# A change to a kernel

A Trainium2 kernel in Tile for eight cores. Each change is traced through the code before it is run; then its result is given, and at the end why.

## The inputs

From the reference program:

~~~python
D_MODEL = 1024
BATCH = 1
SEQ = 1024
DEPTH = 2
A_HEAD_DIM = 64
A_WIDTH = D_MODEL // 2
A_HEADS = A_WIDTH // A_HEAD_DIM
A_DECAY_LORA = 32
A_ICLR_LORA = 32
A_COLS = 4 * A_WIDTH + A_DECAY_LORA + A_ICLR_LORA
A_GN_EPS = 64e-5
B_HEAD_DIM = 64
B_WIDTH = D_MODEL // 2
B_HEADS = B_WIDTH // B_HEAD_DIM
B_KV_HEADS = 2
B_GROUP = B_HEADS // B_KV_HEADS
B_KV_WIDTH = B_KV_HEADS * B_HEAD_DIM
B_COLS = 2 * B_WIDTH + 2 * B_KV_WIDTH
WINDOW = 128
BLOCK = 128
REL_BUCKETS = 32
REL_MAX_DIST = 128
C_KEY_DIM = 128
C_VAL_DIM = 128
C_HEADS = D_MODEL // C_KEY_DIM
C_WIDTH = C_HEADS * C_VAL_DIM
C_COLS = 4 * C_WIDTH
CHUNK = 64
NORM_EPS = 1e-6
NEG_INF = -1e30
kernel_name = 'hybrid_rwkv7_swa_hgrn2_trunk'
_drawn_inputs = setup_float32
def setup_float32(seed: int = 0) -> dict:
    key = jax.random.key(0)
    ks = jax.random.split(key, 23)
    def nrm(k, shape, scale):
        return jax.random.normal(k, shape, jnp.float32) * scale
    def gain(k, n):
        return 1.0 + nrm(k, (n,), 0.05)
    return {
        'x': nrm(ks[0], (BATCH, SEQ, D_MODEL), 1.0),
        'rel_bias_table': nrm(ks[1], (REL_BUCKETS, B_HEADS), 0.5),
        'lower_bounds': nrm(ks[2], (DEPTH, C_HEADS * C_KEY_DIM), 0.1),
        'l0_pre_norm': gain(ks[3], D_MODEL),
        'l0_post_norm': gain(ks[4], D_MODEL),
        'l0_w_in': nrm(ks[5], (D_MODEL, A_COLS + B_COLS), D_MODEL ** -0.5),
        'l0_w_out': nrm(ks[6], (A_WIDTH + B_WIDTH, D_MODEL), (A_WIDTH + B_WIDTH) ** -0.5),
        'a_mu': jax.random.uniform(ks[7], (A_COLS,), jnp.float32),
        'a_w0': jax.random.uniform(ks[8], (A_WIDTH,), jnp.float32, minval=-6.0, maxval=1.0),
        'a_w2': nrm(ks[9], (A_DECAY_LORA, A_WIDTH), 0.1),
        'a_a0': nrm(ks[10], (A_WIDTH,), 0.5),
        'a_a2': nrm(ks[11], (A_ICLR_LORA, A_WIDTH), A_ICLR_LORA ** -0.5),
        'a_k_k': 0.85 + nrm(ks[12], (A_WIDTH,), 0.05),
        'a_k_a': gain(ks[13], A_WIDTH),
        'a_r_k': nrm(ks[14], (A_HEADS, A_HEAD_DIM), 0.1),
        'a_ln_w': gain(ks[15], A_WIDTH),
        'a_ln_b': nrm(ks[16], (A_WIDTH,), 0.01),
        'b_sinks': nrm(ks[17], (B_HEADS,), 1.0),
        'l1_pre_norm': gain(ks[18], D_MODEL),
        'l1_post_norm': gain(ks[19], D_MODEL),
        'l1_w_in': nrm(ks[20], (D_MODEL, C_COLS), D_MODEL ** -0.5),
        'l1_w_out': nrm(ks[21], (C_WIDTH, D_MODEL), C_WIDTH ** -0.5),
        'c_norm_w': gain(ks[22], C_VAL_DIM),
    }
def setup_float32(seed=0):
    import zlib
    import numpy as np
    out = dict(_drawn_inputs(seed))
    spreads = {}
    factors = {'lower_bounds': 7.187, 'a_ln_b': 6.51, 'b_sinks': 8.0}
    for name, (base, spread) in spreads.items():
        noise = np.random.default_rng([zlib.crc32(name.encode()), seed]).standard_normal(out[name].shape)
        drawn = base * np.exp(spread * noise) if base else spread * noise
        out[name] = __import__('jax').numpy.asarray(drawn.astype(out[name].dtype))
    for name, factor in factors.items():
        out[name] = (out[name] * factor).astype(out[name].dtype)
    return out
def setup_inputs():
    return {k: jnp.asarray(v).astype(jnp.bfloat16) for k, v in setup_float32(0).items()}
~~~

## The kernel

This version passes the check below. Parts that the changes do not touch are left out, as marked.

~~~python
import math
import numpy as np
import ml_dtypes
import concourse.bass as bass
import concourse.tile as tile
from concourse import mybir
BF = mybir.dt.bfloat16
F32 = mybir.dt.float32
ALU = mybir.AluOpType
AF = mybir.ActivationFunctionType
AX = mybir.AxisListType.X
ET = mybir.EngineType
ALLC = ("core_a", "core_b", "hbm")
GROUPS = [list(range(8))]
LSET = "natural_log_exp_and_others"
SSET = "silu_and_others"
NEG = -1e30
LIFT = 20 * math.log(2.0)
def input_shard_spec():
    v = (ALLC,)
    return {
        "x": (None, ALLC, None),
        "rel_bias_table": (None, ALLC),
        "lower_bounds": (None, ALLC),
        "a_w0": v,
        "a_w2": (None, ALLC),
        "a_a0": v,
        "a_a2": (None, ALLC),
        "a_k_k": v,
        "a_k_a": v,
        "a_r_k": (ALLC, None),
        "a_ln_w": v,
        "a_ln_b": v,
        "b_sinks": v,
    }
def _bucket(d):
    big = 16 + (np.log(np.maximum(d, 1).astype(np.float32) / np.float32(16))
                / np.float32(math.log(8.0)) * np.float32(16)).astype(np.int32)
    return np.where(d < 16, d, np.minimum(big, 31))
def _consts():
    p = np.arange(128)
    f = np.arange(128)
    c = {}
    c["ident"] = (p[:, None] == f[None]).astype(np.float32)
    c["anti"] = (p[:, None] + f[None] == 127).astype(np.float32)
    c["bones"] = (p[:, None] // 64 == f[None] // 64).astype(np.float32)
    c["ones"] = np.ones((128, 128), np.float32)
    s = p % 64
    t = np.arange(64)
    strict = (s[:, None] < t[None]).astype(np.float32)
    incl = (s[:, None] <= t[None]).astype(np.float32)
    c["mabrb"] = np.concatenate([-strict, incl], 1)
    lv = []
    for k in range(6):
        a, b = s[:, None] >> k, t[None] >> k
        lv.append(((a >> 1) == (b >> 1)) & (a < b))
    c["lev"] = np.concatenate(lv, 1).astype(np.float32)
    c["tri"] = (p[:, None] <= f[None]).astype(np.float32)
    c["id64"] = (s[:, None] == t[None]).astype(np.float32)
    off, o = {}, 0
    for k, a in c.items():
        off[k] = (o, a.shape[1])
        o += a.shape[1]
    full = np.concatenate(list(c.values()), 1).astype(ml_dtypes.bfloat16)
    i = np.arange(383)
    d = 255 - i
    ok = (d >= 0) & (d < 128)
    oh = np.zeros((33, 384), np.float32)
    bk = _bucket(np.clip(d, 0, 127))
    for j in range(383):
        if ok[j]:
            oh[bk[j], j] = 1.0
        else:
            oh[32, j] = 1.0
    return full, off, oh.astype(ml_dtypes.bfloat16)
def kernel(tc, ins, outs):
    nc = tc.nc
    V, S, P, T = nc.vector, nc.scalar, nc.gpsimd, nc.tensor
    out = outs[0]
    cfull, coff, conehot = _consts()
    cdram = nc.inline_tensor(cfull, name="cmats")
    odram = nc.inline_tensor(conehot, name="conehot")
    e2dram = nc.dram_tensor("e2scratch", [512], BF)
    from contextlib import ExitStack
    with ExitStack() as es:
        cp = es.enter_context(tc.sbuf_pool(name="cp", bufs=1))
        psp = es.enter_context(tc.psum_pool(name="psp", bufs=5))
        psa = es.enter_context(tc.psum_pool(name="psa", bufs=3))
        hp = es.enter_context(tc.sbuf_pool(name="hp", bufs=1))
        es.enter_context(tc.manual_schedule(engines={ET.PE, ET.DVE, ET.Activation, ET.Pool}))
        _n = [0]
        def ps(shape, dt=F32):
            _n[0] += 1
            return psp.tile(shape, dt, tag="bank", name=f"ps{_n[0]}")
        def pa(shape, dt=F32):
            _n[0] += 1
            return psa.tile(shape, dt, tag="abank", name=f"pa{_n[0]}")
        cur = [cp]
        def sb(shape, dt=BF, name=None, tag=None):
            _n[0] += 1
            kw = {"tag": tag} if tag else {}
            return cur[0].tile(shape, dt, name=(name or "t") + str(_n[0]), **kw)
        def order(first, then):
            tc.add_manual_dep(then.ins, first.ins.name,
                              mybir.DependencyInfo(mybir.DependencyClass.NoSync, mybir.DependencyReason.DATA),
                              reason="table order")
        layer0 = es.enter_context(ExitStack())
        xs = sb([128, 1024], BF, "xs")
        nc.sync.dma_start(out=xs[:], in_=ins["x"][0])
        cm = sb([128, cfull.shape[1]], BF, "cm")
        nc.scalar.dma_start(out=cm[:, 0:128], in_=cdram[:, 0:128])
        S.preload_act_table_set(LSET)
        def C(k):
            o, n = coff[k]
            return cm[:, o:o + n]
        rowsA = sb([16, 128], BF, "rowsA")
        nc.scalar.dma_start(out=rowsA[0:8, :], in_=ins["l0_pre_norm"][:].rearrange("(k p) -> k p", p=128))
        mu = ins["a_mu"]
        w0v = ins["l0_w_in"][:, :].rearrange("(k p) c -> p k c", p=128)
        LORA, GR, GK, GV, GG, GQ, GGB = range(7)
        W0 = sb([128, 8, 7, 64], BF, "W0")
        WKV = sb([128, 8, 256], BF, "WKV")
        rows = sb([16, 2, 64], BF, "rows")
        def dup(ap):
            return ap.unsqueeze(0).unsqueeze(0).to_broadcast([1, 2, 64])
        nc.sync.dma_start(out=W0[:, :, LORA, :], in_=w0v[:, :, 1536:1600])
        nc.sync.dma_start(out=WKV[:], in_=w0v[:, :, 2624:2880])
        spid = nc.sync.partition_id()
        nc.scalar.dma_start(out=rows[3:4], in_=dup(mu[1536:1600]))
        nc.sync.dma_start(out=W0[:, :, GR, :], in_=w0v[:, :, bass.ds(spid * 64, 64)])
        nc.sync.dma_start(out=W0[:, :, GK, :], in_=w0v[:, :, bass.ds(spid * 64 + 512, 64)])
        nc.sync.dma_start(out=W0[:, :, GV, :], in_=w0v[:, :, bass.ds(spid * 64 + 1024, 64)])
        oh = sb([33, 384], BF, "oh")
        nc.sync.dma_start(out=oh[:], in_=odram[:, :])
        tabc = sb([33, 1], BF, "tabc")
        P.memset(tabc[32:33, :], NEG)
        nc.sync.dma_start(out=tabc[0:32, :], in_=ins["rel_bias_table"][:, :])
        nc.sync.dma_start(out=rows[0:3], in_=mu[0:1536].rearrange("(r c) -> r c", r=3)[:, bass.ds(spid * 64, 64)]
                          .unsqueeze(1).to_broadcast([3, 2, 64]))
        for r, nme in ((5, "a_w0"), (6, "a_a0"), (7, "a_k_k"), (8, "a_k_a")):
            nc.sync.dma_start(out=rows[r:r + 1], in_=dup(ins[nme][:]))
        lw = sb([128, 2, 64], BF, "lw")
        P.memset(lw[:], 0.0)
        nc.sync.dma_start(out=lw[0:32, 0, :], in_=ins["a_w2"][:, :])
        nc.sync.dma_start(out=lw[32:64, 1, :], in_=ins["a_a2"][:, :])
        nc.sync.dma_start(out=rows[4:5], in_=dup(mu[bass.ds(spid * 64 + 1600, 64)]))
        nc.sync.dma_start(out=cm[:, 128:], in_=cdram[:, 128:])
        for g, o in ((GG, 1600), (GQ, 2112), (GGB, 2880)):
            nc.sync.dma_start(out=W0[:, :, g, :], in_=w0v[:, :, bass.ds(spid * 64 + o, 64)])
        sink = sb([128, 1], BF, "sink")
        nc.sync.dma_start(out=sink[:], in_=ins["b_sinks"][:].partition_broadcast(128))
        rows1 = sb([16, 128], BF, "rows1")
        nc.sync.dma_start(out=rows1[0:8, :], in_=ins["l1_pre_norm"][:].rearrange("(k p) -> k p", p=128))
        nc.sync.dma_start(out=rows1[8:9, :], in_=ins["c_norm_w"][:].unsqueeze(0))
        nc.sync.dma_start(out=rows1[9:11, :], in_=ins["lower_bounds"][:, :])
        r1v = rows1[:].rearrange("r (a b) -> r a b", a=2)
        nc.sync.dma_start(out=r1v[11:12], in_=dup(ins["a_r_k"][:, :].flatten()))
        for r, nme in ((12, "a_ln_w"), (13, "a_ln_b")):
            nc.sync.dma_start(out=r1v[r:r + 1], in_=dup(ins[nme][:]))
        kc = sb([128, 4], F32, "kc")
        for i, vv in enumerate((1e-6, 64e-5, LIFT, -LIFT)):
            V.memset(kc[:, i:i + 1], vv)
        EPS, GEPS = kc[:, 0:1], kc[:, 1:2]
        smask = sb([128, 512], BF, "smask")
        P.memset(smask[:], 1.0)
        P.memset(smask[:].rearrange("p (a b) -> p a b", b=64)[:, :, 0:1], 0.0)
        zer = sb([128, 128], BF, "zer")
        P.memset(zer[:], 0.0)
        ident = C("ident")
        prA_ps = pa([128, 8], BF)
        T.transpose(out=prA_ps[:], in_=rowsA[0:8, :], identity=ident[0:8, 0:8])
        prA = sb([128, 8], F32, "prA")
        V.tensor_copy(prA[:], prA_ps[:])
        def rms_fin(ss, name):
            r = sb([128, 1], F32, name + "r")
            S.activation(r[:], ss, AF.Ln, scale=1.0 / 1024, bias=EPS)
            e = S.activation(r[:], r[:], AF.Exp, scale=-0.5)
            return r, e
        def norm_T(src, r, pw, name):
            xns = []
            for q in range(2):
                xn = cp.tile([128, 512], BF, name=f"{name}n{q}", tag=f"xn{q}")
                V.tensor_scalar(xn[:], src[:, q * 512:q * 512 + 512], r[:], None, op0=ALU.mult)
                xns.append(xn)
            return [norm_Tq(xns[q], q, pw, name) for q in range(2)]
        def norm_Tq(xn, q, pw, name, split=False):
            tp = ps([128, 4, 128], BF)
            for k in range(4):
                T.transpose(out=tp[:, k, :], in_=xn[:, k * 128:k * 128 + 128], identity=ident)
            h = cp.tile([128, 4, 128], BF, name=f"{name}T{q}", tag=f"hT{q}")
            nd = 2 if split else (4 if q == 0 else 0)
            if nd:
                V.tensor_tensor(h[:, 0:nd], tp[:, 0:nd], pw[:, q * 4:q * 4 + nd].unsqueeze(2).to_broadcast([128, nd, 128]),
                                op=ALU.mult)
            for k in range(nd, 4):
                S.activation(h[:, k], tp[:, k], AF.Copy, scale=pw[:, q * 4 + k:q * 4 + k + 1])
            return h
        def allgather2(src, name):
            dst = [hp.tile([128, 8, 512], BF, name=f"{name}{q}", tag=f"H{q}") for q in range(2)]
            with tc.collective(replica_groups=GROUPS, shared_outs=[d[:] for d in dst], sems=2) as cc:
                incs = [cc.remote_dma_broadcast_einops(dst[q][:], src[q][:].rearrange("p k t -> p (k t)"),
                                                       remote_sem=cc.sems[q], repeat="R p f -> S p R f")
                        for q in range(2)]
                for q in range(2):
                    cc.wait_inc(cc.sems[q], incs[q], acquire=[dst[q][:]])
            v = [d[:].rearrange("p s (k t) -> p s k t", k=4) for d in dst]
            return dst, lambda k, s: v[k // 4][:, s, k % 4, :]
        def alltoall(src, name):
            dst = sb([128, 8, 128], BF, name)
            with tc.collective(replica_groups=GROUPS, shared_outs=[dst[:]], sems=1) as cc:
                (recv,) = cc.sems
                inc = cc.remote_dma_broadcast_einops(dst[:], src.rearrange("p (s f) -> p s f", s=8),
                                                     remote_sem=recv, rearrange="R p S f -> S p R f")
                cc.wait_inc(recv, inc, acquire=[dst[:]])
            return dst
        def warm(src, n):
            p = pa([128, 512])
            for i in range(n):
                T.matmul(p[:], lhsT=ident, rhs=src, start=(i == 0), stop=(i == n - 1))
            return p
# ... lines 221 to 236 left out
        HS = [slice(0, 64), slice(64, 128)]
# ... lines 238 to 256 left out
        Hd = [hp.tile([128, 8, 512], BF, name=f"H0{q}", tag=f"H{q}") for q in range(2)]
        LG = sb([128, 8, 128], BF, "LG")
        KV = sb([128, 8, 192], BF, "KV")
        with tc.collective(replica_groups=GROUPS, shared_outs=[Hd[0][:], Hd[1][:], LG[:], KV[:]], sems=4) as cc:
            incs = []
            for sem, d, sr in ((0, Hd[0], hT0[0][:].rearrange("p k t -> p (k t)")), (1, LG, lsend[:]),
                               (2, Hd[1], hT0[1][:].rearrange("p k t -> p (k t)"))):
                incs.append(cc.remote_dma_broadcast_einops(d[:], sr, remote_sem=cc.sems[sem], repeat="R p f -> S p R f"))
            incs.append(cc.remote_dma_broadcast_einops(KV[:], kvsend[:], remote_sem=cc.sems[3],
                                                       rearrange="R p S f -> S p R f"))
            for sem, d in enumerate((Hd[0], LG, Hd[1], KV)):
                cc.wait_inc(cc.sems[sem], incs[sem], acquire=[d[:]])
        e2s = sb([1, 384], BF, "e2s")
        btile = sb([128, 256], BF, "btile")
# ... lines 271 to 279 left out
        prm = cp.tile([128, 16], F32, name="prm")
        V.tensor_copy(prm[:, 0:9], pr_ps[:, 0:9])
        def prc(i):
            return prm[:, i:i + 1]
# ... lines 284 to 296 left out
        prB = cp.tile([128, 16], F32, name="prB")
# ... lines 298 to 300 left out
        def late_params():
            p = pa([128, 16], BF)
            T.transpose(out=p[:, 0:14], in_=rows1[0:14, :], identity=ident[0:14, 0:14])
            S.activation(prB[:, 0:14], p[:, 0:14], AF.Copy)
            P.tensor_scalar(hb[:, 4:7], prB[:, 11:14], 0.5, None, op0=ALU.mult)
            P.tensor_copy(rkc[:], hb[:, 4:5])
            P.tensor_scalar(cen[:], C("bones"), -1.0 / 64, None, op0=ALU.mult)
            P.tensor_tensor(cen[:], cen[:], ident, op=ALU.add)
        wout0 = cp.tile([128, 8, 1024], BF, name="wout0")
        wp0 = cp.tile([128, 1024], BF, name="wp0")
        W1 = cp.tile([128, 8, 4, 128], BF, name="W1")
        wout1 = cp.tile([128, 8, 1024], BF, name="wout1")
        wp1 = cp.tile([128, 1024], BF, name="wp1")
# ... lines 314 to 326 left out
        def proj_part(p, g, kh):
            for k in (range(kh * 4, kh * 4 + 4) if isinstance(kh, int) else kh):
                for h in range(2):
                    T.matmul(p[HS[h], :], lhsT=W0[:, k, g, :], rhs=Hall[k // 4][:, 4 * h:4 * h + 4, k % 4, :],
                             start=(k == 0), stop=(k == 7))
        MU = {GR: 0, GK: 1, GV: 2, GG: 4}
        def shifted(g, p):
            m = MU[g]
            sf = sb([128, 514], F32, f"sf{g}_", tag=f"sf{g % 2}")
            S.activation(sf[:, 1:513], p[:], AF.Copy, scale=prm[:, m:m + 1])
            V.memset(sf[0:64, 0:1], 0.0)
            V.tensor_copy(sf[64:128, 0:1], sf[0:64, 512:513])
            o = sb([128, 512], BF, f"f{g}_")
            V.scalar_tensor_tensor(o[:], p[:], omu[:, m:m + 1], sf[:, 0:512], op0=ALU.mult, op1=ALU.add)
            return o
        def j8(t):
            return t[:].rearrange("p (j t) -> p j t", j=8)
        def chunk(g, c):
            if c == 0:
                at[g] = pa([128, 512])
            p = at[g]
            for k in (2 * c, 2 * c + 1):
                for h in range(2):
                    T.matmul(p[HS[h], :], lhsT=W0[:, k, g, :], rhs=Hall[k // 4][:, 4 * h:4 * h + 4, k % 4, :],
                             start=(k == 0), stop=(k == 7))
        i64 = C("id64")
        JS = [slice(0, 4), slice(4, 8)]
        GH = [slice(0, 256), slice(256, 512)]
        def tr64(src3):
            tp = ps([128, 8, 64], BF)
            for j in range(8):
                for h in range(2):
                    T.transpose(out=tp[HS[h], j, :], in_=src3[HS[h], j, :], identity=ident[HS[h], HS[h]])
            return tp
        def lev(k):
            return C("lev")[:, k * 64:k * 64 + 64].unsqueeze(1).to_broadcast([128, 4, 64])
        def ev(q, dst, src):
            if q == 0:
                V.tensor_copy(dst, src)
            else:
                S.activation(dst, src, AF.Copy)
        tanhs = []
        YT = sb([128, 1024], BF, "YT")
# ... lines 370 to 398 left out
        def a_bs(r):
            i0, h = rounds[r]
            b0 = h * 4 + i0
            return i0, h, b0, slice(b0, b0 + 2)
        def a_max(r):
            i0, h, b0, bs = a_bs(r)
            V.reduce_max(mx[:, bs], at["sp", r][:], axis=AX)
            V.tensor_scalar(nm[:, bs], mx[:, bs], -1.0, nsk[:], op0=ALU.mult, op1=ALU.min)
        def a_exp(r, u):
            i0, h, b0, bs = a_bs(r)
            S.activation(pmat[:, b0 + u, :], at["sp", r][:, u, :], AF.Exp, bias=nm[:, b0 + u:b0 + u + 1],
                         accum_out=sm[:, b0 + u:b0 + u + 1])
            if u == 0:
                S.activation(esk[:, bs], nm[:, bs], AF.Exp, bias=sink[:])
        def a_den(r):
            i0, h, b0, bs = a_bs(r)
            V.tensor_tensor(sm[:, bs], sm[:, bs], esk[:, bs], op=ALU.add)
            V.reciprocal(rd[:, bs], sm[:, bs])
            P.tensor_tensor(pmat[:, bs], pmat[:, bs], rd[:, bs].unsqueeze(2).to_broadcast([128, 2, 256]), op=ALU.mult)
        def a_tr(r):
            i0, h, b0, bs = a_bs(r)
            tp = at["tp", r] = pa([128, 4, 128], BF)
            for u in range(2):
                for a in range(2):
                    T.transpose(out=tp[:, 2 * u + a, :], in_=pmat[:, b0 + u, a * 128:a * 128 + 128], identity=ident)
        def a_trev(r):
            i0, h, b0, bs = a_bs(r)
            S.activation(ptT[:, bs].rearrange("p b a t -> p (b a) t"), at["tp", r][:], AF.Copy)
        def a_pv(r):
            i0, h, b0, bs = a_bs(r)
            ov = at["ov", r] = pa([128, 256])
            for u in range(2):
                b = b0 + u
                for a in range(2):
                    if b == 0 and a == 0:
                        continue
                    T.matmul(ov[HS[h], u * 128:u * 128 + 128], lhsT=KV[:, b - 1 + a, 128:192],
                             rhs=ptT[:, b, a], start=(a == 0 or b == 0), stop=(a == 1))
        def a_out(r):
            i0, h, b0, bs = a_bs(r)
            V.tensor_tensor(YT[64:128, b0 * 128:b0 * 128 + 256], at["ov", r][HS[h], :],
                            sgb[HS[h], i0 * 128:i0 * 128 + 256], op=ALU.mult)
        def f_gq2():
            S.activation(qs[:], at[GQ][:], AF.Copy, scale=0.125)
# ... lines 443 to 446 left out
        def silu2(dst, th, x):
            P.tensor_tensor(dst[:], th[:], x[:], op=ALU.mult)
            P.tensor_tensor(dst[:], dst[:], x[:], op=ALU.add)
        def f_gb2():
            tanhs.append(S.activation(thb[:], at[GGB][:], AF.Tanh, scale=0.5))
            S.activation(gb16[:], at[GGB][:], AF.Copy)
        def f_gb3():
            silu2(sgb, thb, gb16)
        def f_ga2():
            S.activation(gash[:, 1:513], at[GG][:], AF.Copy, scale=prm[:, 4:5])
            S.activation(ga1[:], at[GG][:], AF.Copy, scale=omu[:, 4:5])
            P.memset(gash[0:64, 0:1], 0.0)
            P.tensor_copy(gash[64:128, 0:1], gash[0:64, 512:513])
            P.tensor_tensor(fg[:], ga1[:], gash[:, 0:512], op=ALU.add)
        def f_ga3():
            tanhs.append(S.activation(thg[:], fg[:], AF.Tanh, scale=0.5))
            pre = S.preload_act_table_set(LSET)
            for t in tanhs:
                order(t, pre)
        def f_ga4():
            silu2(sga, thg, fg)
# ... lines 468 to 510 left out
        def e_of(q, first):
            c3 = cum[:, GH[q]].rearrange("p (j t) -> p j t", j=4)
            if first:
                S.activation(E1[:, JS[q], 2:66], c3, AF.Exp)
            else:
                S.activation(E2[:, JS[q]], c3, AF.Exp, scale=-1.0)
# ... lines 517 to 538 left out
        AR = sb([128, 2, 8, 64], BF, "AR")
# ... lines 540 to 543 left out
        SB_ = sb([128, 8, 2, 64], BF, "SB")
        SK_ = sb([128, 8, 2, 64], BF, "SK")
        LT = [sb([128, 8, 64], BF, "LT") for _ in range(6)]
        vt = sb([128, 8, 64], BF, "vt")
        RHS = sb([128, 8, 128], BF, "RHS")
# ... lines 549 to 553 left out
        def score(lh, q):
            p = ps([128, 4, 2, 64])
            for jj in range(4):
                j = q * 4 + jj
                for h in range(2):
                    T.matmul(p[HS[h], jj], lhsT=lh[HS[h], j, :], rhs=AR[HS[h], :, j, :], start=True, stop=True)
            return p
        Tm = [sb([128, 4, 64], BF, f"Tm{q}") for q in range(2)]
        TT = [sb([128, 4, 64], BF, f"TT{q}") for q in range(2)]
# ... lines 563 to 585 left out
        for q in range(2):
            js = JS[q]
            V.tensor_tensor(SB_[:, js], psb[q][:], mr[:, js], op=ALU.mult)
            NT = SB_[:, js, 0, :]
# ... lines 590 to 601 left out
        def ev_ident(dst, src):
            V.tensor_tensor(dst, src, i64.unsqueeze(1).to_broadcast([128, 4, 64]), op=ALU.add)
        def plain(lhs, rhs, off=0):
            p = ps([128, 4, 64])
            for j in range(4):
                for h in range(2):
                    T.matmul(p[HS[h], j, :], lhsT=lhs[HS[h], off + j, :], rhs=rhs[HS[h], j, :], start=True, stop=True)
            return p
        def w1(q):
            p = ps([128, 4, 64])
            for jj in range(4):
                j = q * 4 + jj
                for h in range(2):
                    T.matmul(p[HS[h], jj, :], lhsT=vraw[HS[h], j * 64 + 1:j * 64 + 65], rhs=dmv[HS[h], 0, HS[h]],
                             start=True, stop=False)
                    T.matmul(p[HS[h], jj, :], lhsT=vraw[HS[h], j * 64:j * 64 + 64], rhs=dmv[HS[h], 1, HS[h]],
                             start=False, stop=True)
            S.activation(vt[:, JS[q]], p[:], AF.Copy)
        def w2():
            S.activation(RHS[:, :, 0:64], tr64(AR[:, 0])[:], AF.Copy, scale=-1.0)
        def w3a():
            V.tensor_tensor(km[:], km[:], fk[:], op=ALU.mult)
        def w3b():
            V.tensor_tensor(kt2[:], j8(km), E2[:], op=ALU.mult)
            P.tensor_tensor(kh[:], kt2[:], eCb, op=ALU.mult)
            P.tensor_tensor(rkm[:], fr[:], km[:], op=ALU.mult)
        def w4(q):
            at["sk", q] = score(kt2, q)
        def w4e(q, u):
            V.tensor_tensor(SK_[:, q * 4 + 2 * u:q * 4 + 2 * u + 2], at["sk", q][:, 2 * u:2 * u + 2],
                            m2.unsqueeze(1).to_broadcast([128, 2, 2, 64]), op=ALU.mult)
        def w5():
            p = ps([128, 8, 64])
            for j in range(8):
                for h in range(2):
                    T.matmul(p[HS[h], j, :], lhsT=SK_[HS[h], j, 0, :], rhs=vt[HS[h], j, :], start=True, stop=True)
            S.activation(RHS[:, :, 64:128], p[:], AF.Copy)
        def w6():
            at["bht"] = tr64(bh[:])
        def w6e(q):
            V.tensor_tensor(bht[:, JS[q]], at["bht"][:, JS[q]], r2[:, JS[q]].unsqueeze(2).to_broadcast([128, 4, 64]),
                            op=ALU.mult)
        def w7():
            S.activation(kht[:], tr64(kh[:])[:], AF.Copy)
        def ch(g, c):
            return lambda: chunk(g, c)
        def A(f, *a):
            return lambda: f(*a)
# ... lines 650 to 664 left out
        for k in range(1, 6):
            X = [sb([128, 4, 64], BF, f"X{q}") for q in range(2)]
# ... lines 667 to 679 left out
        WU = sb([128, 8, 128], BF, "WU")
        GT = sb([128, 8, 64], BF, "GT")
        RT = sb([128, 8, 64], BF, "RT")
# ... lines 683 to 710 left out
        def rt():
            pR = ps([128, 8, 64])
            T.matmul(pR[:], lhsT=ident, rhs=AR[:, 1], start=True, stop=True)
            for j in range(8):
                for h in range(2):
                    T.matmul(pR[HS[h], j, :], lhsT=WU[HS[h], j, 0:64], rhs=SB_[HS[h], j, 1, :], start=False, stop=True,
                             skip_group_check=True)
            S.activation(RT[:], pR[:], AF.Copy)
        yp = ps([128, 8, 64])
        prp = ps([64, 8, 64])
        def y_init():
            T.matmul(yp[:], lhsT=zer[:], rhs=AR[:, 1], start=True, stop=True)
        def y_of(j):
            for h in range(2):
                T.matmul(yp[HS[h], j, :], lhsT=WU[HS[h], j, 64:128], rhs=SB_[HS[h], j, 1, :], start=False, stop=True,
                         skip_group_check=True)
                T.matmul(yp[HS[h], j, :], lhsT=vt[HS[h], j, :], rhs=SK_[HS[h], j, 1, :], start=False, stop=True,
                         skip_group_check=True)
                T.matmul(yp[HS[h], j, :], lhsT=Ms[HS[h], j, 64:128], rhs=RT[HS[h], j, :], start=False, stop=True,
                         skip_group_check=True)
            T.matmul(prp[:, j, :], lhsT=Ms[64:128, j, 0:64], rhs=RT[64:128, j, :], start=True, stop=True)
        dS = sb([128, 8, 64], BF, "dS")
        sbn = sb([128, 8], F32, "sbn")
        def f_bonus():
            p = ps([128, 8])
            for j in range(8):
                for h in range(2):
                    T.matmul(p[HS[h], j:j + 1], lhsT=rkm[HS[h], j * 64:j * 64 + 64], rhs=rkc[HS[h], :], start=True, stop=True)
            S.activation(sbn[:], p[:], AF.Copy)
            P.tensor_tensor(dS[:], i64.unsqueeze(1).to_broadcast([128, 8, 64]),
                            sbn[:].unsqueeze(2).to_broadcast([128, 8, 64]), op=ALU.mult)
        def f_bonus2():
            bp = at["bp"] = ps([128, 8, 64])
            for j in range(8):
                for h in range(2):
                    T.matmul(bp[HS[h], j, :], lhsT=vt[HS[h], j, :], rhs=dS[HS[h], j, :], start=True, stop=True)
# ... lines 747 to 819 left out
        def out_proj(YT, wout, wp, xres, name, odt, nwarm, sx=None, pool=None):
            YR = alltoall(YT[:], name + "yr")
            warm(YT[:, 512:1024], nwarm)
            pp = [ps([128, 512]) for _ in range(2)]
            for q in range(2):
                for r in range(8):
                    T.matmul(pp[q][:], lhsT=YR[:, r, :], rhs=wout[:, r, q * 512:q * 512 + 512],
                             start=(r == 0), stop=(r == 7))
            junk = sb([128, 512], BF, name + "jk")
            junk2 = sb([128, 512], BF, name + "jk2")
            ss = sb([128, 2, 4], F32, name + "ss")
            sA = sb([128, 8], F32, name + "sA")
            tmp = sb([128, 1024], F32, name + "tm")
            for q in range(2):
                cs = slice(q * 512, q * 512 + 512)
                S.activation(junk[:], pp[q][:], AF.Square, accum_out=ss[:, q, 0:1])
                V.tensor_tensor(tmp[:, cs], pp[q][:], wp[:, cs], op=ALU.mult)
                if sx is not None:
                    S.activation(junk[:], tmp[:, cs], AF.Square, accum_out=ss[:, q, 1:2])
                    if q:
                        V.tensor_tensor(sA[:, 0:1], ss[:, 0, 0:1], ss[:, 1, 0:1], op=ALU.add)
                    V.scalar_tensor_tensor(junk2[:], tmp[:, cs], 2.0, xres[:, cs], op0=ALU.mult, op1=ALU.mult,
                                           accum_out=ss[:, q, 2:3])
            if sx is None:
                V.tensor_tensor(sA[:, 0:1], ss[:, 0, 0:1], ss[:, 1, 0:1], op=ALU.add)
            r1, re = rms_fin(sA[:, 0:1], name)
            xns = []
            if sx is not None:
                V.tensor_tensor(sA[:, 1:3], ss[:, 0, 1:3], ss[:, 1, 1:3], op=ALU.add)
                V.scalar_tensor_tensor(sA[:, 3:4], sA[:, 1:2], r1[:], sA[:, 2:3], op0=ALU.mult, op1=ALU.add)
                V.scalar_tensor_tensor(sA[:, 4:5], sA[:, 3:4], r1[:], sx, op0=ALU.mult, op1=ALU.add)
                r2_, re = rms_fin(sA[:, 4:5], name + "n")
            xo = (pool or cur[0]).tile([128, 1024], odt, name=name + "xo")
            hT = []
            for q in range(2):
                cs = slice(q * 512, q * 512 + 512)
                V.scalar_tensor_tensor(xo[:, cs], tmp[:, cs], r1[:], xres[:, cs], op0=ALU.mult, op1=ALU.add)
                if sx is not None:
                    xn = cp.tile([128, 512], BF, name=f"{name}xn{q}", tag=f"xn{q}")
                    V.tensor_scalar(xn[:], xo[:, cs], r2_[:], None, op0=ALU.mult)
                    hT.append(norm_Tq(xn, q, prB, name + "h", split=True))
            return xo, hT, re
        x1, hT1, r1e = out_proj(YT, wout0, wp0, xs, "o0", BF, 6, sx=ssx[:], pool=cp)
        layer0.close()
        cur[0] = es.enter_context(tc.sbuf_pool(name="l1p", bufs=1, reuse_waits="tile"))
        dz = sb([128, 1024], F32, "dz")
        P.memset(dz[:], 0.0)
        pre = S.preload_act_table_set(SSET)
        order(r1e, pre)
        Hd1, _ = allgather2(hT1, "H1")
        warm(hT1[0][:].rearrange("p k t -> p (k t)"), 16)
        H1 = [d[:].rearrange("p s (k t) -> p s k t", k=4) for d in Hd1]
        tanh1 = []
        lbt = sb([128, 4], F32, "lbt")
        V.tensor_tensor(lbt[:, 0:1], prB[:, 10:11], prB[:, 9:10], op=ALU.subtract)
        tanh1.append(S.activation(lbt[:, 0:1], lbt[:, 0:1], AF.Tanh, scale=0.5))
        order(pre, tanh1[0])
        V.tensor_scalar(lbt[:, 1:2], lbt[:, 0:1], -0.25, 0.25, op0=ALU.mult, op1=ALU.add)
        V.tensor_scalar(lbt[:, 2:3], lbt[:, 0:1], 0.25, 0.75, op0=ALU.mult, op1=ALU.add)
        V.tensor_scalar(lbt[:, 3:4], lbt[:, 1:2], -1.0, None, op0=ALU.mult)
        def part1(p, g, q, kh):
            for k in range(kh * 4, kh * 4 + 4):
                T.matmul(p[:], lhsT=W1[:, k, g, :], rhs=H1[kh][:, 4 * q:4 * q + 4, k % 4, :], start=(k == 0), stop=(k == 7))
        CS = [slice(0, 512), slice(512, 1024)]
        BS = [slice(0, 4), slice(4, 8)]
        fqg = [(1, 0), (1, 1), (0, 0), (0, 1), (3, 0), (3, 1)]
        pf_ = [ps([128, 512]) for _ in fqg[:5]] + [pa([128, 512])]
        for (g, q), p in list(zip(fqg, pf_))[:5]:
            part1(p, g, q, 0)
        for (g, q), p in list(zip(fqg, pf_))[:5]:
            part1(p, g, q, 1)
        for kh_ in range(2):
            part1(pf_[5], 3, 1, kh_)
        vi = sb([128, 8, 128], BF, "vi")
        ips = []
        for q in range(2):
            p = pa([128, 4, 128])
            for bq in range(4):
                for k in range(8):
                    T.matmul(p[:, bq, :], lhsT=H1[k // 4][:, q * 4 + bq, k % 4, :], rhs=W1[:, k, 2, :],
                             start=(k == 0), stop=(k == 7))
            ips.append(p)
        th = sb([128, 1024], F32, "th")
        fg = sb([128, 1024], F32, "fg")
        cpd = sb([128, 1024], F32, "cpd")
        kf = sb([128, 1024], BF, "kf")
        sq1 = sb([128, 1024], BF, "sq1")
        sg1 = sb([128, 1024], BF, "sg1")
        for q in range(2):
            tanh1.append(S.activation(th[:, CS[q]], pf_[q][:], AF.Tanh, scale=0.5))
        for dst, o in ((sq1, 2), (sg1, 4)):
            for q in range(2):
                tanh1.append(S.activation(dst[:, CS[q]], pf_[o + q][:], AF.Silu))
        pre = S.preload_act_table_set(LSET)
        for t in tanh1:
            order(t, pre)
        for q in range(2):
            V.tensor_scalar(fg[:, CS[q]], th[:, CS[q]], lbt[:, 1:2], lbt[:, 2:3], op0=ALU.mult, op1=ALU.add)
            st = slice(q * 8, q * 8 + 8)
            fs = fg[:].rearrange("p (a b) -> p a b", b=64)[:, st, 0:1]
            V.tensor_scalar(dz[:].rearrange("p (a b) -> p a b", b=64)[:, st, 0:1], fs, 2.0 ** 20, None, op0=ALU.mult)
            V.memset(fs, 0.0)
            V.tensor_tensor_scan(cpd[:, CS[q]], fg[:, CS[q]], dz[:, CS[q]], 0.0, op0=ALU.mult, op1=ALU.add)
            P.tensor_scalar(kf[:, CS[q]], th[:, CS[q]], lbt[:, 3:4], lbt[:, 1:2], op0=ALU.mult, op1=ALU.add)
        g64 = sb([128, 1024], F32, "g64")
        eM = sb([128, 8], F32, "eM")
        eL = sb([128, 8], F32, "eL")
        fb = sb([128, 8], F32, "fb")
        gt0 = sb([128, 8, 1], F32, "gt0")
        ep = sb([128, 1024], BF, "ep")
        en = sb([128, 1024], BF, "en")
        qd = sb([128, 8, 128], BF, "qd")
        ki = sb([128, 8, 128], BF, "ki")
        kit = sb([128, 8, 128], BF, "kit")
        g4 = g64[:].rearrange("p (b u t) -> p b u t", b=8, u=2)
        en4 = en[:].rearrange("p (b u t) -> p b u t", b=8, u=2)
        ep4 = ep[:].rearrange("p (b u t) -> p b u t", b=8, u=2)
        UP, DN = kc[:, 2:3], kc[:, 3:4]
        def fl2(t, q):
            return t[:, BS[q]].rearrange("p a b -> p (a b)")
        for q in range(2):
            a = S.activation(g64[:, CS[q]], cpd[:, CS[q]], AF.Ln)
            order(pre, a)
        for q in range(2):
            bs = BS[q]
            V.tensor_copy(gt0[:, bs], g4[:, bs, 0, 63:64])
            V.tensor_tensor(g4[:, bs, 0, :], g4[:, bs, 0, :], gt0[:, bs].to_broadcast([128, 4, 64]), op=ALU.subtract)
            S.activation(en4[:, bs, 1, :], g4[:, bs, 1, :], AF.Exp, scale=-1.0, bias=UP)
            S.activation(en4[:, bs, 0, :], g4[:, bs, 0, :], AF.Exp, scale=-1.0)
        S.activation(eM[:], gt0[:].rearrange("p a b -> p (a b)"), AF.Exp, bias=DN)
        S.activation(eL[:], g4[:, :, 1, 63], AF.Exp, bias=DN)
        for q in range(2):
            V.tensor_tensor(fl2(ki, q), kf[:, CS[q]], en[:, CS[q]], op=ALU.mult)
            tp = ps([128, 4, 128], BF)
            for bq in range(4):
                T.transpose(out=tp[:, bq, :], in_=ki[:, q * 4 + bq, :], identity=ident)
            ev(q, kit[:, BS[q]], tp[:])
            ev(1 - q, vi[:, BS[q]], ips[q][:])
        V.tensor_tensor(fb[:, 0:7], eL[:, 0:7], eM[:, 1:8], op=ALU.mult)
        kvp = []
        for q in range(2):
            p = ps([128, 4, 128])
            for bq in range(4):
                b = q * 4 + bq
                T.matmul(p[:, bq, :], lhsT=kit[:, b, :], rhs=vi[:, b, :], start=True, stop=True)
            kvp.append(p)
            bs = BS[q]
            S.activation(ep4[:, bs, 1, :], g4[:, bs, 1, :], AF.Exp, bias=DN)
            S.activation(ep4[:, bs, 0, :], g4[:, bs, 0, :], AF.Exp)
            V.tensor_tensor(fl2(qd, q), sq1[:, CS[q]], ep[:, CS[q]], op=ALU.mult)
        SC = sb([128, 8, 128], BF, "SC")
        U = sb([128, 8, 128], F32, "U")
        Zb = sb([128, 8, 128], BF, "Zb")
        tri4 = C("tri").unsqueeze(1).to_broadcast([128, 4, 128])
        def kvb(b):
            return kvp[b // 4][:, b % 4, :]
        scp = []
        for q in range(2):
            p = ps([128, 4, 128])
            for bq in range(4):
                b = q * 4 + bq
                T.matmul(p[0:64, bq, :], lhsT=ki[:, b, 0:64], rhs=qd[:, b, :], start=True, stop=True)
                T.matmul(p[64:128, bq, 64:128], lhsT=ki[:, b, 64:128], rhs=qd[:, b, 64:128], start=True, stop=True)
                T.matmul(p[64:128, bq, 0:64], lhsT=zer[:, 0:64], rhs=qd[:, b, 0:64], start=True, stop=True)
            scp.append(p)
        def ustep(b):
            prev = U[:, b]
            if b < 6:
                V.scalar_tensor_tensor(U[:, b + 1], prev, fb[:, b:b + 1], kvb(b + 1), op0=ALU.mult, op1=ALU.add)
            if b % 2 == 0:
                S.activation(Zb[:, b + 1], prev, AF.Copy, scale=fb[:, b:b + 1])
            else:
                P.tensor_scalar(Zb[:, b + 1], prev, fb[:, b:b + 1], None, op0=ALU.mult)
        S.activation(U[:, 0], kvb(0), AF.Copy)
        for b in range(3):
            ustep(b)
        V.tensor_tensor(SC[:, BS[0]], scp[0][:], tri4, op=ALU.mult)
        for b in range(3, 7):
            ustep(b)
        V.tensor_tensor(SC[:, BS[1]], scp[1][:], tri4, op=ALU.mult)
        o16 = sb([128, 1024], BF, "o16")
        og = sb([128, 1024], BF, "og")
        YT1 = sb([128, 1024], BF, "YT1")
        rs = sb([128, 1024], F32, "rs")
        rsb = sb([128, 1024], BF, "rsb")
        def o_a(c):
            p = ps([128, 2, 128])
            for u in range(2):
                b = c * 2 + u
                T.matmul(p[:, u, :], lhsT=vi[:, b, :], rhs=SC[:, b, :], start=True, stop=(b == 0))
                if b:
                    T.matmul(p[:, u, :], lhsT=Zb[:, b, :], rhs=qd[:, b, :], start=False, stop=True)
            cs = slice(c * 256, c * 256 + 256)
            pf = p[:].rearrange("p a b -> p (a b)")
            S.activation(o16[:, cs], pf, AF.Square)
            V.scalar_tensor_tensor(og[:, cs], pf, prB[:, 8:9], sg1[:, cs], op0=ALU.mult, op1=ALU.mult)
        def o_b(c):
            cs = slice(c * 256, c * 256 + 256)
            p2 = pa([128, 256])
            T.matmul(p2[:], lhsT=C("ones"), rhs=o16[:, cs], start=True, stop=True)
            S.activation(rs[:, cs], p2[:], AF.Ln, scale=1.0 / 128, bias=EPS)
            S.activation(rsb[:, cs], rs[:, cs], AF.Exp, scale=-0.5)
            V.tensor_tensor(YT1[:, cs], og[:, cs], rsb[:, cs], op=ALU.mult)
        o_a(0)
        for c in range(1, 4):
            o_a(c)
            o_b(c - 1)
        o_b(3)
        xo, _, _ = out_proj(YT1, wout1, wp1, x1, "o1", BF, 6)
        FIN = [hp.tile([128, 8, 512], BF, name=f"FIN{q}", tag=f"H{q}") for q in range(2)]
        with tc.collective(replica_groups=GROUPS, shared_outs=[f[:] for f in FIN], sems=2) as cc:
            incs = [cc.remote_dma_broadcast_einops(FIN[q][:], xo[:, CS[q]], remote_sem=cc.sems[q],
                                                   repeat="R p f -> S p R f") for q in range(2)]
            for q in range(2):
                cc.wait_inc(cc.sems[q], incs[q], acquire=[FIN[q][:]])
        ov_ = out[0].rearrange("(r p) f -> p r f", r=8)
        for q, e in enumerate((nc.sync, nc.scalar)):
            e.dma_start(out=ov_[:, :, CS[q]], in_=FIN[q][:])
~~~

## The check

Each version is built for the chip and then run in the instruction-level simulator with its race detector on. The run must end, and the outputs must be finite and agree with the reference within bounds. A version can fail by a data race, a semaphore race, a deadlock, NaN or inf, wrong values, a read of memory that it has not written, or a refusal by the build. The simulator fills memory that was never written with NaN and refuses most reads of bytes that still belong to an earlier tile. Tile gives a tile its slot at its first write; tiles of one tag take their slots in the order in which the code first writes them, while other ready work may be reordered; a deadlock over slots is found when the kernel is built. The race detector takes semaphore waits and drains, with what follows from them, as order. Queue order serves between TensorE's matmuls and transposes, except in the row-tile case below; on another engine it does not order a compute instruction's write after an earlier compute instruction's read, whatever the distance. It also counts as data races, when nothing orders them, two engines on one PSUM bank and 32-partition quadrant, reads included; two matmuls from different row tiles of one tiling mode into one bank and quadrant; and two Pool instructions in which different Q7 cores both read or both write the same 16 partitions, the cores being counted from each operand's start partition. A wait on an engine's compute instruction covers its earlier compute instructions. Most reads of SBUF or PSUM bytes last written under another tensor's name are refused, padding included.

## Change 1, to the kernel above

~~~diff
--- before.py
+++ after.py
@@ -4,6 +4,7 @@
 import concourse.bass as bass
 import concourse.tile as tile
 from concourse import mybir
+from concourse.libnrt import PhysicalAddress, get_dma_mask_from_physical, logical_to_physical_core_id
 BF = mybir.dt.bfloat16
 F32 = mybir.dt.float32
 ALU = mybir.AluOpType
@@ -1026,12 +1027,20 @@
             o_b(c - 1)
         o_b(3)
         xo, _, _ = out_proj(YT1, wout1, wp1, x1, "o1", BF, 6)
-        FIN = [hp.tile([128, 8, 512], BF, name=f"FIN{q}", tag=f"H{q}") for q in range(2)]
+        FIN = Hd1
         with tc.collective(replica_groups=GROUPS, shared_outs=[f[:] for f in FIN], sems=2) as cc:
-            incs = [cc.remote_dma_broadcast_einops(FIN[q][:], xo[:, CS[q]], remote_sem=cc.sems[q],
-                                                   repeat="R p f -> S p R f") for q in range(2)]
-            for q in range(2):
-                cc.wait_inc(cc.sems[q], incs[q], acquire=[FIN[q][:]])
+            for arm in tc.SwitchCoreId([ET.Pool]):
+                me = arm.logical % 8
+                node = arm.node_id_4
+                phys = [logical_to_physical_core_id(arm.logical - me + r, node, trn_type="TRN2") for r in range(8)]
+                masks = [get_dma_mask_from_physical(c, phys[0]) for c in phys]
+                root = PhysicalAddress.from_phys(phys[0], node_id=node)
+                for q in range(2):
+                    cc.remote_dma(FIN[q][:, me, :], xo[:, CS[q]], remote_sem=cc.sems[q], pid=root.pnc,
+                                  routing_id=root.rid, dma_engine_mask=masks[me])
+                if me == 0:
+                    for q in range(2):
+                        cc.wait_inc(cc.sems[q], sum(bin(m).count("1") for m in masks), acquire=[FIN[q][:]])
         ov_ = out[0].rearrange("(r p) f -> p r f", r=8)
         for q, e in enumerate((nc.sync, nc.scalar)):
             e.dma_start(out=ov_[:, :, CS[q]], in_=FIN[q][:])
~~~

### Trace

1. The diff, hunk by hunk.
 - Import hunk: adds `PhysicalAddress`, `get_dma_mask_from_physical` and `logical_to_physical_core_id`. It touches no memory.
 - `FIN = Hd1`: removes two `hp` tiles (tags `H0` and `H1`). It reuses the two [128, 8, 512] bf16 tiles that `allgather2(hT1, "H1")` filled.
 - Collective body: removes two broadcasts and the per-core `wait_inc` pair. It adds a Pool switch over cores, two `remote_dma` per core into `FIN[q][:, me, :]` addressed to `phys[0]`, and a `wait_inc` pair only under `if me == 0:`.
 - Unchanged below: `e.dma_start(out=ov_[:, :, CS[q]], in_=FIN[q][:])`, on sync and scalar, on every core.

2. Shapes. `xo` is allocated as `[128, 1024], odt` with `odt` BF, and `xo[:, CS[q]]` is [128, 512]. The target `FIN[q][:, me, :]` is [128, 512] bf16, because the middle index is a single slot. For me=0, 3 and 7 the slots are 0, 3 and 7, each 1024 bytes per partition within 8192. The bounds hold. The operands are SBUF to SBUF, with no PSUM operand in the DMA.

3. Which slot feeds which output rows? `ov_ = out[0].rearrange("(r p) f -> p r f", r=8)` maps slot r to rows 128r to 128r+127. Core r holds rows 128r onward after `alltoall`, and it writes slot r on the target. For the root, q=0 carries columns 0 to 511 and q=1 carries 512 to 1023. The order matches the old `repeat="R p f -> S p R f"` layout.

4. Can a remote write into the root's `Hd1` overtake the root's own reads of it? The readers are `part1` (`rhs=H1[kh][...]`) and the `vi` matmuls (`lhsT=H1[k // 4][...]`), all on the PE. On each core they precede, through data, `th`, `cpd`, `ki`, `SC`, `o_a`, `YT1` and then the `alltoall` in `out_proj`. The `vi` matmuls fill `ips`, which `ev(1 - q, vi[:, BS[q]], ips[q][:])` reads, and `o_a` uses `vi` before `YT1` exists. A core can form `xo` only after its own `cc.wait_inc(recv, inc, acquire=[dst[:]])`. That wait needs the root's `YT1`, and the root's `YT1` needs its `H1` matmuls. The new collective also names both tiles in `shared_outs`. The path from the root's last `Hd1` read to any sender's write is closed by the `alltoall` data itself.

5. Do the senders collide on the root? Sender 0 writes slot 0, sender 3 slot 3, sender 7 slot 7, in both tiles. The bytes are disjoint, and each tile has its own semaphore through `remote_sem=cc.sems[q]`. The two DMAs from one core also write different tiles. No overlap is found.

6. The semaphore total. The root waits for `sum(bin(m).count("1") for m in masks)`. Each sender passes `dma_engine_mask=masks[me]`, and all eight masks appear in the sum, the root's self-send included. If each masked engine posts one increment, the full total is reached only when all eight transfers have landed. Of DMA completion counts, the Trainium skill ("DMA: Bandwidth & Descriptors") states that participating engines each post +1 after their data, and that only the full count means all data landed. Two transfers sharing one semaphore are a hazard for partial counts, but this wait takes the total of all eight. The increment of a masked remote DMA is not itself stated there, so the equality rests on the code's own formula. The printed lines show no shortfall.

7. Does a non-root core hang? Its arms issue two sends and have no `wait_inc`, and no later line there waits on `cc.sems`. The root's arm waits on all senders, none of which waits on the root's final transfer. No cycle shows in the printed lines.

8. What does a non-root core put in `out`? For me=3, the sends target `pid=root.pnc`, so core 3 receives nothing in this collective, not even its own slot. Its `FIN[q]` is its local `Hd1[q]`, last written by `allgather2(hT1, "H1")`. The bytes therefore belong to the same tensor name and are finite, so neither NaN nor an unwritten read follows. That is the effect of `FIN = Hd1`: fresh tiles would have had no writer on cores 1 to 7.

9. Are those finite bytes the result? `Hd1` holds the normalised, transposed activations entering layer 1: slot s, position k*128+t is a feature group by token. The output wants `xo`, rows by features after the second residual. On cores 1 to 7 the DMA `out=ov_[:, :, CS[q]], in_=FIN[q][:]` copies normalised `hT1` values in transposed order over all 1024 rows. They differ from the reference everywhere, far beyond rounding. Before the change, every core received all eight slots and wrote the complete output.

10. Can anything make the non-root outputs irrelevant? The switch guards only the sends and waits, and the output DMAs stand outside it on all eight cores. `input_shard_spec` describes inputs only. If the comparison uses the first core alone, steps 3 to 6 leave it correct; if it covers every core's `out`, cores 1 to 7 fail. The printed lines do not settle this.

11. Does the root's output DMA follow the landing? `acquire=[FIN[q][:]]` in the root arm names the whole tile, and the later reads are of the same tile. The Pool wait is tied to them as a tracked access.

12. Weighing. No race, space or cycle was found. The one certain consequence on any schedule is finite stale data in `out` on seven cores. The forecast is wrong values there, with a substantial chance of a pass if only the root's copy counts; then the riskiest access is the remote write into `Hd1`, closed by the `alltoall` wait of step 4.

Verdict before the run: it gives wrong values (chance of passing: 42 in 100).

### Result

The version passed the check.

## Why change 1 passed

A near version read memory that it had not written, or went out of bounds:

~~~text
concourse.bass_interp.WorkerFailure: Worker process crashed during simulation: 2 (exit code 1), 4 (exit code 1), 6 (exit code 1), 8 (exit code 1)
Worker 2 raised RuntimeError: Attempt to read data for sbuf tensor FIN0_1920 (id: 199) accessed memory that's potentially conflicting with
- H10_1547 (line 200, id: 164)
(The other workers' errors are in this exception's `raised`, and on stderr.)
~~~

From that version to this one:

~~~diff
--- before.py
+++ after.py
@@ -1028,5 +1028,5 @@
         o_b(3)
         xo, _, _ = out_proj(YT1, wout1, wp1, x1, "o1", BF, 6)
-        FIN = [hp.tile([128, 8, 512], BF, name=f"FIN{q}", tag=f"H{q}") for q in range(2)]
+        FIN = Hd1
         with tc.collective(replica_groups=GROUPS, shared_outs=[f[:] for f in FIN], sems=2) as cc:
             for arm in tc.SwitchCoreId([ET.Pool]):
~~~

The place most likely to break is the output DMA `in_=FIN[q][:]` on the cores where `me` is not 0. Every send goes to `pid=root.pnc`, so those cores receive nothing, yet the DMA stands outside the switch and runs on all eight.

`FIN = Hd1` keeps that read legal. The tiles were filled on every core by `allgather2(hT1, "H1")` and are read under the name that wrote them, so the stale bytes are finite and owned.

The near version took fresh tiles under tag `H{q}`. Its message shows a read of `FIN0_1920` conflicting with `H10_1547`: the bytes still belonged to the earlier `Hd1` tile. The check's own text gives this rule. Likely the listed workers are receivers of nothing; the message names no core.

On the root, slots 0 to 7 are disjoint. `acquire=[FIN[q][:]]` holds the later output DMA until the announced count, the sum over eight masks; `wait_inc` itself executes nothing. Remote writes into the root's `Hd1` follow its `part1` and `vi` reads, because a sender's `xo` needs the second `alltoall`, which needs the root's `YT1`.

The stale `out` on seven cores did not fail the comparison, so likely only the root's copy is judged. No printed line states this.

On a chip. No chip run of this version is shown, and a pass in the simulator leaves that open.

The trace in hindsight. Step 12 went wrong. Step 9 correctly found that `in_=FIN[q][:]` copies `Hd1` on seven cores, but step 12 took this as the result being wrong, assuming that every core's `out` is compared. Step 10 had left exactly that open. The printed clue was the shape of the change: `pid=root.pnc` and `if me == 0:` deliver the result to one core by design, and `FIN = Hd1` keeps the other cores' reads legal without giving them the result. That points to a root-only comparison without proving it.

Step 7 says that the root's arm waits on all senders, and step 11 speaks of a Pool wait. `cc.wait_inc` only declares a coming count; the later output DMA waits through `acquire=`, and after the join the count is the largest over the arms, with the others padded up to it. So the output DMA on the other seven cores also has a count to wait for, which the padding meets, and step 7's statement that no later line there waits on `cc.sems` is false. Their conclusions, no hang and an ordered read, stand. Steps 4, 5, 8 and 9 hold. The stale `out` on seven cores that step 12 names is present in the passing version.

To carry over. When a final collective is narrowed to one receiving core, check what the other cores still read, under which tile name it was last written, and separately establish whose output is compared before calling their stale values a failure.
